# A change to a kernel

A Trainium2 kernel in raw Bass. Each change is traced through the code before it is run; then its result is given, and at the end why.

## The inputs

From the reference program:

~~~python
D_MODEL = 1024
BATCH = 1
SEQ = 256
DEPTH = 2
D_MIX = D_MODEL
GROUP_W = D_MIX // 4
HEAD_DIM = 64
GLA_HEADS = GROUP_W // HEAD_DIM
GLA_GATE_RANK = 16
GLA_GATE_NORMALIZER = 16.0
GLA_CHUNK = 64
FOX_HEADS = GROUP_W // HEAD_DIM
FOX_BLOCK = 128
SSM_HEADS = GROUP_W // HEAD_DIM
SSM_HEAD_DIM = HEAD_DIM
SSM_GROUPS = 2
SSM_STATE = 128
SSM_CONV = 4
SSM_CHUNK = 128
SSM_XBC = GROUP_W + 2 * SSM_GROUPS * SSM_STATE
SC_GROUPS = 4
SC_CONV = 3
D_FF = 2816
EPS = 1e-6
GLA_COLS = 4 * GROUP_W + GLA_GATE_RANK
FOX_COLS = 3 * GROUP_W + FOX_HEADS
SSM_COLS = GROUP_W + SSM_XBC + SSM_HEADS
SC_COLS = 3 * GROUP_W
IN_COLS = GLA_COLS + FOX_COLS + SSM_COLS + SC_COLS
NSA_HEADS = 8
NSA_KV_HEADS = 2
NSA_GROUP = NSA_HEADS // NSA_KV_HEADS
MOBA_HEADS = 8
MIX_WIDTH = (NSA_HEADS + MOBA_HEADS) * HEAD_DIM
ROT_DIM = HEAD_DIM // 4
ROPE_THETA = 500000.0
CMP_LEN = 32
CMP_STRIDE = 16
CMP_HIDDEN = 256
SLC_BLOCK = 64
SLC_TOPN = 16
WINDOW = 512
MOBA_BLOCK = 256
MOBA_TOPK = 3
def setup_inputs(seed=0):
    out = dict(first_inputs(seed))
    for name, value in second_inputs(seed + 1).items():
        if name != "x":
            out[name + "_2"] = value
    return out
def setup_inputs(seed=0):
    import zlib
    import numpy as np
    out = dict(_drawn_inputs(seed))
    spreads = {}
    factors = {'ffn1_norm': 3.231,
     'gla_b_gate': 3.86,
     'gla_norm': 8.0,
     'fox_b_forget': 2.673,
     'fox_q_norm': 6.02,
     'fox_k_norm': 7.46,
     'fox_out_norm': 4.628,
     'ssm_conv_b': 3.214,
     'ssm_norm': 4.972,
     'sc_out_norm': 5.037,
     'ffn2_norm': 5.89,
     'norm_ffn1_2': 8.0,
     'norm_mix_2': 8.0,
     'pos_ck_2': 8.0,
     'pos_cv_2': 18.985,
     'norm_ffn2_2': 8.0,
     'norm_final_2': 7.847}
    for name, (base, spread) in spreads.items():
        noise = np.random.default_rng([zlib.crc32(name.encode()), seed]).standard_normal(out[name].shape)
        drawn = base * np.exp(spread * noise) if base else spread * noise
        out[name] = jnp.asarray(drawn.astype(out[name].dtype))
    for name, factor in factors.items():
        out[name] = (out[name] * factor).astype(out[name].dtype)
    return out
~~~

## The kernel

This version passes the check below. Parts that the changes do not touch are left out, as marked.

~~~python
from contextlib import ExitStack
import numpy as np
import concourse.bass as bass
from concourse import mybir
F32 = mybir.dt.float32
F32R = mybir.dt.float32r
I32 = mybir.dt.int32
ALU = mybir.AluOpType
ACT = mybir.ActivationFunctionType
AX = mybir.AxisListType.X
P = 128
SEQ, D, FF, DEPTH = 256, 1024, 2816, 2
NT = SEQ // P
KD = D // P
GW, HD, H = 256, 64, 4
EPS = 1e-6
NEG = -1e30
SCALE = HD ** -0.5
SLOT = 1024
RING = 6
AHEAD = 4
STEPS = FF // P
FFN_SLOTS = 3 * STEPS
CHUNKS1 = 30
WO_SLOTS = KD
MIX1 = CHUNKS1 - 1 + WO_SLOTS
STAGES1 = CHUNKS1 + WO_SLOTS
NO_SLOT = 7
CMP_SLOTS = 4
CHUNKS = 31
MIX2 = CHUNKS + WO_SLOTS
LAYER1 = 2 * FFN_SLOTS + MIX1
LAYER2 = 2 * FFN_SLOTS + MIX2
N_SLOTS = DEPTH * (LAYER1 + LAYER2)
NCMP = 15
# ... lines 36 to 42 stand in the diff
    assert c != NO_SLOT
    return c - (c > NO_SLOT)
IP_BANK1 = [6, 5, 4, 7] + [6 - m % 2 for m in range(4, CHUNKS1 // 2)]
SCORED1, TURNED1 = {21: 0, 22: 1}, {22: 0, 23: 1}
AFTER1 = {9: (("gla_z", 0),), 15: (("xsT", 3), ("qk_sums", 4)), 16: (("rowsT", 2),),
          17: (("seg0", 0), ("seg1", 1), ("sc0", 7)), 18: (("fox_rq", 2), ("fox_rk", 3)), 19: (("seg2", 0), ("seg3", 1), ("sc1", 4)),
          21: (("ssd_y", 7),), 22: (("fox_o0", 4),), 23: (("fox_o1", 0), ("ssd_sums", 7)),
          24: (("gla_kd", 1), ("gla_att0", 2), ("gla_att1", 3), ("ssd_r", 7)), 25: (("fox_sums", 4),), 26: (("fox_r", 4),),
          27: (("gla_kv", 7),), 29: (("gla_o", 1),), 30: (("gla_sums", 2),), 31: (("gla_r", 2), ("sc_sums", 3)), 32: (("sc_r", 3),)}
BRANCHES = ("ssd", "fox", "gla", "sc")
GAIN_AT = {"gla": 0, "fox": 2, "ssd": 4, "sc": 6}
KSW, Q0, KVC, GATES, VSW, Q1, M0, MV0, M1, M2, M3, CK, MV1, CV = range(14)
FIRST = {KSW: 0, Q0: 2, KVC: 4, GATES: 6, VSW: 7, Q1: 9, M0: 11, MV0: 13, M1: 15, M2: 17, M3: 19, CK: 21, MV1: 25, CV: 27}
LAST = {m: (FIRST[m + 1] if m < CV else CHUNKS) - 1 for m in FIRST}
OF_CHUNK = {c: m for m in FIRST for c in range(FIRST[m], LAST[m] + 1)}
ENDED = {LAST[m] + 1: m for m in FIRST}
ROPED = [KSW, Q0, Q1, M0, M1, M2, M3]
IP_BANK = {KSW: 6, Q0: 4, KVC: 5, GATES: 6, VSW: 5, Q1: 6, M0: 5, MV0: 6, M1: 5, M2: 6, M3: 5, CK: 6, MV1: 5, CV: 0}
ROPE_AT = {LAST[m] + 1 + (m == KSW): m for m in ROPED}
NEIGHBOURS = [i + 8 if i < 8 else i - 8 if i < 16 else i for i in range(32)]
TAKEN = {6: (KVC,), 7: (Q0,), 8: (GATES,), 9: (VSW,), 11: (Q1,), 15: (MV0,), 27: (MV1,)}
PAIRS = 12
SCORED = {8: 0, 10: 1, 11: 2, 12: 3, 13: 4, 14: 5, 15: 6, 16: 7, 17: 8, 19: 9, 21: 10, 25: 11}
TURNED = {c + (5 if p == 10 else 2): p for c, p in SCORED.items()}
WEIGHED = {c + {9: 4, 10: 2, 11: 3}.get(p, 1): p for c, p in TURNED.items()}
HID0_TURNED, KC_DONE, CMP_SCORED, CMP_BACK, CMP_TURNED = 25, 27, 29, 30, 32
HID1_TURNED, VC_DONE, CMP_WEIGHED = CHUNKS, CHUNKS + 1, CHUNKS + 2
SKIPS = {MIX1: (8, 13, 18, 27, 31), MIX2: (4, 13, 19)}
# ... lines 71 to 96 left out
        self.of, self.count, self.fulls = {}, [0] * 8, [0] * 8
    def add(self, name, bank, by_slot=None, times=1):
        self.of[name] = (bank, self.count[bank], self.fulls[bank], by_slot)
# ... lines 100 to 109 left out
    for T in range(NT):
        for half in range(2):
# ... lines 112 to 114 left out
    for T in range(NT):
        for half in range(2):
# ... lines 117 to 202 left out
def build(nc, x_d, xt_d, w_d, gain_d, last_gain_d, par1_d, par2_d, con_d, out_d):
    with ExitStack() as ctx:
        def sb(name, shape, dt=F32):
            return ctx.enter_context(nc.sbuf_tensor(name, shape, dt))
        def sem(name):
            return ctx.enter_context(nc.semaphore(name))
        raw = sb("raw", [P, RING, SLOT])
        whi = sb("whi", [P, RING, SLOT], F32R)
        wlo = sb("wlo", [P, RING, SLOT], F32R)
        x = sb("x", [P, NT, D])
        xs = sb("xs", [P, NT, D])
# ... lines 214 to 227 left out
        stat = sb("stat", [P, 256])
# ... lines 229 to 241 left out
            pass
        def carve(fields):
            part, at = {}, 0
            for name, width in fields:
                if isinstance(width, str):
                    part[name] = part[width]
                else:
                    part[name] = at
                    at += width
            assert at <= MIX_W, at
            return part
        M1_ = carve([
            ("xbcs", 6 * SEQ), ("siluz", 512), ("silug", 512), ("lrT", SEQ), ("rows", 6 * SEQ), ("rsp", SEQ),
            ("FR", SEQ), ("FL", SEQ), ("DL", SEQ), ("DR", SEQ), ("gq", 512), ("gk", 512), ("gates", 3 * 512), ("eb", 512), ("enb", 512),
            ("fqk", 1024), ("fsq", 1024), ("fT", 1024), ("bv", 512), ("xd", 512), ("av", "xd"), ("avs", "lrT"),
            ("Lm", 1536), ("Mt", 1536), ("P", "Lm"), ("pt", "Mt"), ("kdT", "xbcs"), ("attT", "fqk"), ("states", "rows"), ("Y", "gates"),
            ("sq", "fsq"), ("dc", "fT"), ("dy", "Lm"),
            ("dt", 8), ("nm", 8), ("rowsum", 8), ("rl", 8), ("rf", 16), ("ralogx", 1)])
        M2_ = carve([
            ("kx", 1024), ("blk", 960), ("kr", 512), ("qraw", 1024), ("qr", 1024), ("mr", 2048),
            ("vsw", 512), ("mv", 1024), ("gate", 64), ("hidT", 512), ("hid", 128),
            ("hu", 128), ("hk", 64), ("hv", 128), ("hvr", 256), ("kc", 32), ("vcd", 512), ("cs", 256), ("cpT", 256),
            ("P", 2304), ("pt", 1536), ("nm", 8), ("rowsum", 8), ("fac", 8),
            ("cmx", 16), ("cfac", 16)])
        def m1(name, width):
            return mix[:, M1_[name]:M1_[name] + width]
        def m2(name, width):
            return mix[:, M2_[name]:M2_[name] + width]
# ... lines 270 to 275 stand in the diff
        hi_done = sem("hi_done")
        split_done = sem("split_done")
        slot_used = sem("slot_used")
        bank_full = [sem(f"bank_full{b}") for b in range(8)]
        bank_read = [sem(f"bank_read{b}") for b in range(8)]
        sq_done = sem("sq_done")
        ones_set = sem("ones_set")
        thi_done = sem("thi_done")
        lower_done, summed, rooted_done = sem("lower_done"), sem("summed"), sem("rooted_done")
        sg_done = sem("sg_done")
        hf_done = sem("hf_done")
        hhi_done = sem("hhi_done")
        act_own, dve_own = sem("act_own"), sem("dve_own")
        sm_max = sem("sm_max")
        events = {}
        def ev(name):
            if name not in events:
                events[name] = sem(name)
            return events[name]
        def wait_full(eng, L, name):
            b, _, _, by_slot = L.turns.of[name]
            if by_slot is None:
                eng.wait_ge(bank_full[b], L.fulls(name) + 1)
            else:
                eng.wait_ge(slot_used, L.slot0 + (by_slot + 1 + RING))
        def wait_drained(eng, L, name):
            b, k = L.bank(name)
            eng.wait_ge(bank_read[b], k + 2)
# ... lines 304 to 324 left out
        def split_columns(L, n):
            gated = L.blk and 0 <= n - L.gated < 3
            return slice(0, len(GATED_KS[n - L.gated]) * GATED if gated else SLOT)
# ... lines 328 to 354 left out
            if m in (Q0, Q1):
                c = (m == Q1) * 512
                return m2("qr", 1024)[:, c:c + 512]
            c = [M0, M1, M2, M3].index(m) * 512
            return m2("mr", 2048)[:, c:c + 512]
        y_sum = xs[:].rearrange("p t n -> p (t n)")[:, 0:1024]
        last_gain = mix[:, SPARE:SPARE + D]
        layers = [Layer(l, blk) for blk in range(2) for l in range(DEPTH)]
        behind = dict(zip(range(len(layers)), layers[1:]))
        block = ctx.enter_context(nc.Block())
        @block.sync
        def _(sp):
            def snap(value):
                return value if isinstance(value, int) else sp.snap(value)
            def load(L, n, i=0):
                place, uses = L.raw_use(n)
                slot = snap(L.slot0 + n + RING * i)
                last = L.before(n)
                if last in L.whole:
                    free = snap(L.slot0 + (last + 1 + RING))
                    sp.wait_ge(slot_used, free)
                else:
                    free = snap(L.splits(last) + RING * i)
                    sp.wait_ge(split_done, free)
                sp.dma_start(raw[:, place, :], w_d[bass.ds(slot, 1)].rearrange("a p n -> (a p) n")).then_inc(s_raw[place], 16)
            def layer(l, blk):
                L = Layer(l, blk)
# ... lines 382 to 388 stand in the diff
                        if n == 2:
                            for T in range(NT):
                                sp.dma_start(x[:, T, :], x_d[:, T, :]).then_inc(s_x[T], 16)
                with sp.Fori(0, FFN_SLOTS // RING - begun) as i:
                    for n in range(RING):
                        load(L, n, i + begun)
                row = snap(l + 0)
                done = snap(L.slot0 + RING)
                sp.wait_ge(slot_used, done)
                src, width = (par2_d, PAR2_W) if blk else (par1_d, PAR1_W)
                sp.dma_start(par[:, 0:width], src[bass.ds(row, 1)].rearrange("a p n -> (a p) n")).then_inc(s_par, 16)
                for n in range(FFN_SLOTS, FFN_SLOTS + mixer):
                    load(L, n)
                with sp.Fori(0, FFN_SLOTS // RING) as i:
                    for n in range(RING):
                        load(L, FFN_SLOTS + mixer + n, i)
                if L.deep == 2 * DEPTH - 1:
                    mixed = snap(L.slot0 + FFN_SLOTS + mixer + RING)
                    sp.wait_ge(slot_used, mixed)
                    sp.dma_start(last_gain, last_gain_d).then_inc(s_par, 16)
                row = snap(L.deep + 1)
                b, k = L.bank(("norm", 2, KD // 2 - 1))
                used = snap(k + 2)
                sp.wait_ge(bank_read[b], used)
                sp.dma_start(gain[:], gain_d[bass.ds(row, 1)].rearrange("a p n -> (a p) n")).then_inc(s_gain, 16)
            def last_uses(place):
                return (sum(p % RING == place for p in positions(MIX1)) + sum(p % RING == place for p in positions(MIX2))) * DEPTH
            for blk in range(2):
                for l in range(DEPTH):
                    layer(l, blk)
            sp.wait_ge(ev("first_ready"), 2)
            sp.dma_start(out_d[:, 0, :], xs[:, 0, :]).then_inc(s_out, 16)
            sp.wait_ge(ev("left_ready"), 1)
            sp.dma_start(out_d[:, NT - 1, 0:LEFT], xs[:, NT - 1, 0:LEFT]).then_inc(s_out, 16)
            sp.wait_ge(s_out, 3 * 16)
            sp.wait_ge(s_gain, 16 * (2 * DEPTH + 1))
            for place in range(RING):
                sp.wait_ge(s_raw[place], 16 * last_uses(place))
        @block.gpsimd
        def _(pool):
            def split_lo(L, n, i=0):
                place, _ = L.raw_use(n)
                pool.wait_ge(hi_done, L.splits(n) - RING + RING * i)
                cols = split_columns(L, n)
                nc.gpsimd.tensor_tensor(wlo[:, place, cols], raw[:, place, cols], whi[:, place, cols].bitcast(F32), ALU.subtract).then_inc(split_done, 1)
            def lower_half(n, half):
# ... lines 435 to 449 stand in the diff
            for L in layers:
                mixer = MIX2 if L.blk else MIX1
                begun = L.deep == 0
                if begun:
                    for n in range(4, RING):
                        split_lo(L, n)
                with pool.Fori(0, FFN_SLOTS // RING - begun) as i:
                    for n in range(RING):
                        split_lo(L, n, i + begun)
                for n in range(FFN_SLOTS, FFN_SLOTS + mixer):
                    if n not in L.whole:
                        split_lo(L, n)
                with pool.Fori(0, FFN_SLOTS // RING) as i:
                    for n in range(RING):
                        split_lo(L, FFN_SLOTS + mixer + n, i)
            power, v = stat[:, 16:17], stat[:, 24:24 + NT]
            pool.wait_ge(sq_done, 2 * DEPTH * 6 * NT)
            nc.gpsimd.memset(power, -0.5).then_inc(ev("power_set"), 1)
            pool.wait_ge(ev("power_set"), 1)
            for T in range(NT):
                pool.wait_ge(sq_done, 2 * DEPTH * 6 * NT + 2 * T + 2)
                nc.gpsimd.tensor_scalar(v[:, T:T + 1], stat[:, P + T:P + T + 1], stat[:, P + NT + T:P + NT + T + 1], EPS, ALU.add, ALU.add).then_inc(ev("last_mean"), 1)
                pool.wait_ge(ev("last_mean"), T + 1)
                nc.gpsimd.tensor_tensor(stat[:, T:T + 1], v[:, T:T + 1], power, ALU.pow).then_inc(ev("last_root"), 1)
        @block.tensor
        def _(pe):
            def wait_slot(L, n, i=0):
                pe.wait_ge(split_done, L.splits(n) + RING * i)
            def fm_part(L, n, out, ks, w, start, stop, ready=None, wide=False):
                r = L.pos[n] % RING
                for k in ks:
                    both, hi = turned_x(w, k), whi[:, r, k * P:(k + 1) * P]
# ... lines 482 to 488 left out
                for k in ks:
                    lo = wlo[:, r, k * P:(k + 1) * P]
# ... lines 491 to 508 left out
            def root_spread(L, w, name):
                out = claim(pe, L, name)
                pe.wait_ge(ev("root_ready"), 3 * L.deep + w + 1)
                for T in range(NT):
                    mm = pe.transpose(out[:, T * P:(T + 1) * P], stat[:, T:T + 1].to_broadcast([P, P]), ident)
                full(L, name, mm)
            def tm_half(L, n, out, T):
# ... lines 516 to 518 left out
                for k in range(KD):
                    r, c = L.pos[n + k // 4] % RING, (k % 4) * GW
                    hi, lo = whi[:, r, c:c + GW], wlo[:, r, c:c + GW]
# ... lines 522 to 531 left out
            def gated_part(L, j, T, out):
                r = L.pos[L.gated + j] % RING
                for i, k in enumerate(GATED_KS[j]):
                    hi, lo = whi[:, r, i * GATED:(i + 1) * GATED], wlo[:, r, i * GATED:(i + 1) * GATED]
# ... lines 536 to 540 left out
            def acc_part(L, n, ahi, alo, acc, half, T, first, last):
                r = L.pos[n] % RING
                o = (claim(pe, L, acc(T, half)) if first else psum(L, acc(T, half)))[:]
                hi, lo = whi[:, r, half * 512:(half + 1) * 512], wlo[:, r, half * 512:(half + 1) * 512]
# ... lines 545 to 565 left out
                        for T in range(NT):
                            mm = acc_part(L, n, ahi, alo, acc, half, T, False, n == last)
                        if half == 1:
                            mm.then_inc(slot_used, 1)
                            if n == slots[0][0]:
                                x_turned(*next_norm, 0)
            def last_tail(L, slots, acc):
                last = slots[-1][0]
                for n, ahi, alo, inputs_ready in slots:
                    inputs_ready()
                    wait_slot(L, n)
                    for half in range(2):
                        acc_part(L, n, ahi, alo, acc, half, 0, False, n == last)
                for half in range(2):
                    for n, ahi, alo, _ in slots:
                        mm = acc_part(L, n, ahi, alo, acc, half, NT - 1, False, n == last)
                        if half == 1:
                            mm.then_inc(slot_used, 1)
            def x_turned(L, w, half):
                for T in range(NT):
                    updated(pe, L, w, T, half)
                outs = [claim(pe, L, ("norm", w, j)) for j in (2 * half, 2 * half + 1)]
                for j, out in zip((2 * half, 2 * half + 1), outs):
                    for c in range(2):
                        for T in range(NT):
                            k = 2 * j + c
                            mm = pe.transpose(out[:, c * SEQ + T * P:c * SEQ + (T + 1) * P], x[:, T, k * P:(k + 1) * P], ident)
                    full(L, ("norm", w, j), mm)
# ... lines 594 to 610 stand in the diff
                    mm = pe.matmul(out[:, 0:SEQ], wlo[:, n, k * P:(k + 1) * P], thi[:, k, :], start=False, stop=k == KD - 1, skip_group_check=True)
                if half:
                    mm.then_inc(slot_used, 1)
            def first_steps(L):
                for j in range(KD // 2):
                    pe.sem_inc(bank_full[j], 1)
                for half in range(2):
                    for n in range(2):
                        first_half_tile(L, n, half)
                for half in range(2):
                    first_half_tile(L, 2, half)
                pe.wait_ge(s_con, 16)
                root_spread(L, 0, ("R", 0))
                for half in range(2):
                    first_half_tile(L, 3, half)
            def ffn(L, f, next_norm):
                base = f * (FFN_SLOTS + (MIX2 if L.blk else MIX1))
                steps0 = (2 * L.deep + f) * STEPS
                accs = lambda T, half: ("acc", f, T, half)
                def gate_up(n, s, turn, i=0, midway=None, wide=True):
                    b, k = L.bank(("up", f, s))
                    pe.wait_ge(bank_read[b], k + turn + 1)
                    fm_tile(L, base + n, bank[2 * s], i, 2 * f, midway=midway, wide=wide)
                    fm_tile(L, base + n + 1, bank[2 * s + 1], i, 2 * f, wide=wide)
                def h_ready(step, i=0):
                    b, k = L.bank(("up", f, step % 2))
                    pe.wait_ge(bank_read[b], k + step // 2 + 2 + i)
                def down(n, step, i=0, first=False):
# ... lines 639 to 665 left out
            half_rows = lambda h: slice(HD * h, HD * h + HD)
# ... lines 667 to 687 left out
                    fm_tile(L, n, out, w=1, midway=(lambda: root_spread(L, 1, ("R", "mix"))) if c == 2 else None)
                else:
                    fm_tile(L, n, out, ready=(lambda j: wait_drained(pe, L, ("norm", 1, j))) if c == 4 else None)
            def first_mixer(L):
# ... lines 692 to 728 left out
                def segments(heads):
# ... lines 730 to 734 left out
                    for h in heads:
                        rows = slice(32 * h, 32 * h + 4)
                        pe.matmul(out[h][:, 0:SEQ], DL[rows, 0:P], DR[rows, :], start=False, stop=False, skip_group_check=True)
                    for h in heads:
                        rows = slice(32 * h, 32 * h + 4)
# ... lines 740 to 766 left out
                def pair_scores(t):
# ... lines 768 to 773 left out
                    for T, cols in ((0, slice(0, P)), (1, slice(P, 3 * P))):
                        for e in range(2):
                            rows = half_rows(e)
                            pe.matmul(out[e][:, cols], fT[rows, 0, t, T * P:(T + 1) * P], fT[rows, 1, t, 0:(T + 1) * P], start=False, stop=False, skip_group_check=True)
                    for T, cols in ((0, slice(0, P)), (1, slice(P, 3 * P))):
                        for e in range(2):
                            h = 2 * t + e
                            rows = slice(32 * h, 32 * h + 4)
                            mm = pe.matmul(out[e][:, cols], FL[rows, T * P:(T + 1) * P], FR[rows, 0:(T + 1) * P], start=False, stop=(T == 1), skip_group_check=True)
# ... lines 783 to 807 left out
                def gla_scores():
                    out = [claim(pe, L, f"gla_att{e}") for e in range(2)]
                    wait_drained(pe, L, ("ip", GQ))
                    for T in range(NT):
                        for t in range(2):
                            c, tok = (2 * T + t) * P, slice(t * SEQ + T * P, t * SEQ + (T + 1) * P)
# ... lines 814 to 852 left out
                for c in range(2, STAGES1):
# ... lines 854 to 862 left out
                    else:
# ... lines 864 to 868 left out
                        elif c == STAGES1 - 2:
# ... lines 870 to 918 left out
            def second_mixer(L):
                kr, qr, mr = m2("kr", 512), m2("qr", 1024), m2("mr", 2048)
                vsw, mv = m2("vsw", 512), m2("mv", 1024)
                def chunk(c):
# ... lines 923 to 929 left out
                    elif c == FIRST[VSW]:
# ... lines 931 to 933 left out
                    elif c == LAST[VSW]:
                        gated_part(L, 1, 1, out).then_inc(slot_used, 1)
                        gated_part(L, 2, 1, out).then_inc(slot_used, 1)
                    elif m in (MV0, MV1):
                        tm_half(L, FFN_SLOTS + FIRST[m], out, c - FIRST[m])
                    elif m in (CK, CV):
# ... lines 940 to 942 left out
                def compress(c, s, n, out):
# ... lines 944 to 946 left out
                    pe.wait_ge(s_raw[place], 16 * uses + 16)
                    for k in range(4):
                        step = 4 * s + k
                        at, wide = (c * NCT + step) * 2 * NCMP, 32 if step < NCT - 1 else 2 * NCMP
                        mm = pe.matmul(out[32 * k:32 * k + wide, 0:256], m2("blk", 960)[:, at:at + wide], raw[:, place, k * 256:(k + 1) * 256],
                                       start=(s == 0), stop=(s == CMP_SLOTS - 1), skip_group_check=True)
                    mm.then_inc(slot_used, 1)
                def pair_scores(p):
# ... lines 955 to 962 left out
                    for h in range(2):
                        rows = slice(HD * h, HD * h + HD)
                        pe.matmul(out[h][:, 0:P], q[rows, 0:P], k[rows, 0:P], start=True, stop=False, skip_group_check=True)
                    for h in range(2):
                        rows = slice(HD * h, HD * h + HD)
# ... lines 968 to 1043 left out
                for c in range(2, MIX2):
# ... lines 1045 to 1054 left out
                    else:
# ... lines 1056 to 1061 left out
                        elif n < KD - 2:
# ... lines 1063 to 1065 left out
                        elif n == KD - 2:
# ... lines 1067 to 1083 left out
            pe.sem_inc(slot_used, RING)
            pe.wait_ge(ones_set, 1)
            for _ in range(WARM):
# ... lines 1087 to 1092 left out
        def _(act):
            def split_hi(L, n, i=0):
                place, uses = L.raw_use(n)
                act.wait_ge(s_raw[place], 16 * uses + 16 * i + 16)
                act.wait_ge(slot_used, L.slot0 + (L.before(n) + 1 + RING) + RING * i)
                cols = split_columns(L, n)
                nc.scalar.copy(whi[:, place, cols], raw[:, place, cols]).then_inc(hi_done, 1)
            def squares(L, w, half):
                for T in range(NT):
                    updated(act, L, w, T, half)
                    h = slice(half * 512, half * 512 + 512)
                    c = P + NT * half + T
                    nc.scalar.activation(xs[:, T, h], x[:, T, h], ACT.Square, scale=D ** -0.5,
                                     accum_out=stat[:, c:c + 1]).then_inc(sq_done, 1)
            def upper_x(L, w, half):
                for j in (2 * half, 2 * half + 1):
                    wait_full(act, L, ("norm", w, j))
                    for c in range(2):
                        k = 2 * j + c
                        nc.scalar.activation(turned_x(w, k)[:, 0, :], psum(L, ("norm", w, j))[:, c * SEQ:(c + 1) * SEQ], ACT.Copy,
                                             scale=gain_of(L, w, k)).then_inc(thi_done, 1)
            def root_kept(L, name):
                wait_full(act, L, name)
                drained(L, name, nc.scalar.copy(root[:], psum(L, name)[:, 0:SEQ]))
            def norm(L, w, soon):
                if w == 0:
                    act.wait_ge(s_gain, 16 * L.deep + 16)
                upper_x(L, w, 0)
                for n in soon[0:1]:
                    split_hi(L, n)
                squares(L, w, 0)
                for n in soon[1:2]:
                    split_hi(L, n)
                upper_x(L, w, 1)
                squares(L, w, 1)
                for n in soon[2:]:
                    split_hi(L, n)
                split_hi(L, ffn_slot(L, w))
            def first_norm(L):
                act.sem_inc(hi_done, 1)
                act.wait_ge(s_gain, 16)
                for half in range(2):
                    for k in range(4 * half, 4 * half + 4):
                        if k % 2 == 0:
# ... lines 1137 to 1146 stand in the diff
            def normalised(L):
                root_kept(L, ("R", "mix"))
                for j in range(KD // 2):
                    act.wait_ge(ev("rescaled"), 4 * L.deep + j + 1)
                    nc.scalar.copy(thi[:, 2 * j:2 * j + 2, :], psum(L, ("norm", 1, j))[:].rearrange("p (k n) -> p k n", k=2)).then_inc(ev("upper_again"), 1)
                    if j != 2:
                        split_hi(L, FFN_SLOTS + AHEAD + 1 + min(j, 2))
            def ffn(L, f, last=False):
                base = f * (FFN_SLOTS + (MIX2 if L.blk else MIX1))
                steps0 = (2 * L.deep + f) * STEPS
                def lower_kept(s, j, up, i=0):
                    act.wait_ge(slot_used, L.slot0 + (base + up + 1 + RING) + RING * i)
                    nc.scalar.copy(kept[:, s], tiles[s][:, :, SEQ:2 * SEQ]).then_inc(lower_done, 1)
                def step(s, j, between, behind, i=0, at=None):
                    c = s * SEQ if at is None else at
                    act.wait_ge(rooted_done, steps0 + (j + 1) + 2 * i)
                    nc.scalar.activation(kept[:, s, 0, :], tiles[s][:, 0, 0:SEQ], ACT.Silu).then_inc(sg_done, 1)
                    for n in between:
                        split_hi(L, base + n, i)
                    act.wait_ge(hf_done, steps0 + (j + 1) + 2 * i)
                    nc.scalar.copy(hhi[:, c:c + SEQ], tiles[s][:, 1, 0:SEQ]).then_inc(hhi_done, 1)
                    for n in behind:
                        split_hi(L, base + n, i)
                lower_kept(0, 0, 1)
                root_kept(L, ("R", f))
                step(0, 0, (), (5, 6))
                lower_kept(1, 1, 3)
                step(1, 1, (7,), (8, 9))
# ... lines 1175 to 1183 left out
            def first_mixer(L, own):
# ... lines 1185 to 1193 left out
                def with_squares(name, copy, square, done, source, scale=1.0):
                    wait_full(act, L, name)
                    nc.scalar.activation(square, source, ACT.Square).then_inc(done, 1)
                    drained(L, name, nc.scalar.activation(copy, source, ACT.Copy, scale=scale))
# ... lines 1198 to 1200 left out
                def pair_exps(t):
                    act.wait_ge(sm_max, L.l * 2 + (t + 1))
                    for e in range(2):
                        S, pr = psum(L, ("s", t, e)), m1("P", 1536)[:, (2 * t + e) * 384:(2 * t + e + 1) * 384]
                        for T, cols in ((0, slice(0, P)), (1, slice(P, 3 * P))):
                            f = T * 4 + t * 2 + e
                            ins = nc.scalar.activation(pr[:, cols], S[:, cols], ACT.Exp, bias=m1("nm", 8)[:, f:f + 1], accum_out=m1("rowsum", 8)[:, f:f + 1])
# ... lines 1208 to 1213 left out
                for c in range(STAGES1):
# ... lines 1215 to 1246 left out
                    if c == 30:
                        wait_full(act, L, "gla_o")
                        nc.scalar.activation(m1("sq", 1024)[:, 0:512], psum(L, "gla_o")[:], ACT.Square).then_inc(ev("gla_squares"), 1)
# ... lines 1250 to 1262 left out
                    if c == 14:
                        wait_drained(act, L, "gla_z")
                        gb = m1("gates", 1536)[:, 1024:1536]
                        nc.scalar.activation(m1("eb", 512), gb, ACT.Exp, scale=-1.0 / 16)
                        nc.scalar.activation(m1("enb", 512), gb, ACT.Exp, scale=1.0 / 16).then_inc(ev("gla_exp"), 1)
                    if c in SCORED1:
                        pair_exps(SCORED1[c])
                    if c == 23:
                        wait_drained(act, L, "ssd_y")
                        nc.scalar.activation(m1("sq", 1024)[:, 0:512], m1("Y", 1536)[:, 0:512], ACT.Square).then_inc(ev("ssd_squares"), 1)
                    if c == 30:
                        wait_drained(act, L, ("ip", DB))
                        nc.scalar.activation(m1("sq", 1024)[:, 512:1024], m1("dy", 512), ACT.Square).then_inc(ev("sc_squares"), 1)
# ... lines 1276 to 1279 left out
            def second_mixer(L, own):
# ... lines 1281 to 1284 left out
                def taken(m):
# ... lines 1286 to 1293 left out
                    elif m in (Q0, Q1):
# ... lines 1295 to 1297 left out
                    elif m in (GATES, VSW):
                        T = int(m == VSW)
                        nc.scalar.activation(m2("gate", 64)[:, T * 32:T * 32 + 24], out[:, GW:GATED], ACT.Exp, scale=-1.0).then_inc(ev("gates_exp"), 1)
# ... lines 1301 to 1303 left out
                def pair_exps(p):
                    act.wait_ge(sm_max, DEPTH * 2 + L.l * PAIRS + (p + 1))
                    for h in range(2):
                        S = psum(L, ("s", p, h))
                        pr = probs_of(p, h)
                        for T, cols in ((0, slice(0, P)), (1, slice(P, 3 * P))):
                            f = p % 2 * 4 + T * 2 + h
                            ins = nc.scalar.activation(pr[:, cols], S[:, cols], ACT.Exp, bias=m2("nm", 8)[:, f:f + 1],
                                                       accum_out=m2("rowsum", 8)[:, f:f + 1])
                        drained(L, ("s", p, h), ins)
                def pair_normal(p):
                    act.wait_ge(ev("fac_ready"), L.l * PAIRS + (p + 1))
                    for h in range(2):
                        pr = probs_of(p, h)
                        for T, cols in ((0, slice(0, P)), (1, slice(P, 3 * P))):
                            f = p % 2 * 4 + T * 2 + h
                            ins = nc.scalar.activation(pr[:, cols], pr[:, cols], ACT.Copy, scale=m2("fac", 8)[:, f:f + 1])
# ... lines 1321 to 1330 left out
                def hidden_exp(c):
                    act.wait_ge(ev(f"gelu_in{c}"), L.one)
                    part = lambda ap: ap.rearrange("p (t n) -> p t n", n=32)[:, :, 0:2 * NCMP]
                    nc.scalar.activation(part(psum(L, ("hidT", c))[:, 128:192]), part(m2("hu", 128)[:, c * 64:c * 64 + 64]), ACT.Exp,
                                         scale=-2.0 * 0.044715 * (2.0 / np.pi) ** 0.5).then_inc(ev(f"gelu_e{c}"), 1)
                for c in range(MIX2):
# ... lines 1337 to 1350 left out
                    if c - 1 == CMP_BACK:
                        act.wait_ge(ev("cmp_max"), L.one)
                        scores = psum(L, "cmp_s")[:, 0:256]
                        nc.scalar.activation(scores, scores, ACT.Exp, scale=SCALE).then_inc(ev("cmp_exp"), 1)
# ... lines 1355 to 1393 left out
            for T in range(NT):
                for half in range(2):
                    wait_drained(act, end, ("acc", 1, T, half))
                    h, c = slice(half * 512, half * 512 + 512), P + NT * half + T
                    nc.scalar.activation(mix[:, 4096 + 512 * (2 * T + half):4608 + 512 * (2 * T + half)], x[:, T, h], ACT.Square, scale=D ** -0.5, accum_out=stat[:, c:c + 1]).then_inc(sq_done, 1)
                    if (T, half) == (NT - 1, 0):
                        act.wait_ge(ev("last_root"), 1)
                        act.wait_ge(ev("gained"), 2)
                        nc.scalar.activation(xs[:, 0, 512:D], xs[:, 0, 512:D], ACT.Copy, scale=stat[:, 0:1]).then_inc(ev("first_ready"), 1)
            act.wait_ge(ev("last_root"), NT)
            act.wait_ge(ev("gained"), 2 * NT)
            nc.scalar.activation(xs[:, NT - 1, LEFT:D], xs[:, NT - 1, LEFT:D], ACT.Copy, scale=stat[:, NT - 1:NT]).then_inc(ev("right_ready"), 1)
            act.wait_ge(ev("right_ready"), 1)
            nc.scalar.dma_start(out_d[:, NT - 1, LEFT:D], xs[:, NT - 1, LEFT:D]).then_inc(s_out, 16)
        @block.vector
        def _(dve):
# ... lines 1410 to 1428 left out
            def roots(own, squares_done, ready):
                dve.wait_ge(sq_done, squares_done)
                zero, v, t, vh = (bank[7][:, 2 * i:2 * i + NT] for i in range(4))
                y = stat[:, 0:NT]
                own.link(dve.memset(zero, 0.0))
                for T in range(NT):
                    own.step(dve.scalar_tensor_tensor(v[:, T:T + 1], zero[:, 0:1], stat[:, P + T:P + T + 1], stat[:, P + NT + T:P + NT + T + 1],
# ... lines 1436 to 1441 left out
                for step in range(3):
                    own.link(dve.tensor_tensor(t, vh, y, ALU.mult))
                    own.link(dve.tensor_tensor(t, t, y, ALU.mult))
                    if step < 2:
                        own.link(dve.scalar_tensor_tensor(y, t, 1.5, y, ALU.add, ALU.mult))
                dve.scalar_tensor_tensor(y, t, 1.5, y, ALU.add, ALU.mult).then_inc(ready, 1)
            def lower_x(L, w, half):
                for j in (2 * half, 2 * half + 1):
                    dve.wait_ge(thi_done, 28 * L.deep + ((0, 8, 20)[w] + 2 * j + 2))
                    for c in range(2):
                        k = 2 * j + c
                        xhi, xlo = (turned_x(w, k)[:, i, :] for i in range(2))
                        ins = dve.scalar_tensor_tensor(xlo, psum(L, ("norm", w, j))[:, c * SEQ:(c + 1) * SEQ], gain_of(L, w, k),
                                                       xhi.bitcast(F32), ALU.mult, ALU.subtract)
                    if w == 1:
                        ins.then_inc(ev("early_lower"), 1)
                    else:
                        drained(L, ("norm", w, j), ins)
            def add_to_x(L, name, factor, half, tiles=range(NT)):
                for T in tiles:
                    wait_full(dve, L, name(T, half))
                    part = x[:, T, half * 512:(half + 1) * 512]
                    drained(L, name(T, half), dve.scalar_tensor_tensor(part, psum(L, name(T, half))[:], factor, part, ALU.mult, ALU.add))
            def norm(L, own, w, added=None):
                for half in range(2):
                    if added is not None:
                        add_to_x(*added, half)
# ... lines 1469 to 1478 stand in the diff
                    ins.then_inc(ev("first_lower"), 1)
                    if k % 2:
# ... lines 1481 to 1496 stand in the diff
                def scaled(j):
                    out = psum(L, ("norm", 1, j))
                    for c in range(2):
                        part = out[:, c * SEQ:(c + 1) * SEQ]
                        ins = dve.scalar_tensor_tensor(part, part, gain_of(L, 1, 2 * j + c), root[:], ALU.mult, ALU.mult)
                    ins.then_inc(ev("rescaled"), 1)
                def lower(j):
                    dve.wait_ge(ev("upper_again"), 4 * L.deep + j + 1)
                    drained(L, ("norm", 1, j), dve.tensor_tensor(tlo[:, 2 * j:2 * j + 2, :], psum(L, ("norm", 1, j))[:].rearrange("p (k n) -> p k n", k=2),
                                                                 thi[:, 2 * j:2 * j + 2, :].bitcast(F32), ALU.subtract))
                scaled(0)
                for j in range(1, KD // 2):
                    scaled(j)
                    lower(j - 1)
                lower(KD // 2 - 1)
            def rooted(own, L, m):
                out = psum(L, ("ip", m))[:].rearrange("p (t n) -> p t n", t=2)
                own.link(dve.tensor_tensor(out, out, root[:].unsqueeze(1).to_broadcast([P, 2, SEQ]), ALU.mult))
            def ffn(L, f):
                base = f * (FFN_SLOTS + (MIX2 if L.blk else MIX1))
                steps0 = (2 * L.deep + f) * STEPS
                def step(s, j, up, i=0, at=None, wide=True):
                    c = s * SEQ if at is None else at
                    both, gate, h = tiles[s][:, :, 0:SEQ], kept[:, s, 0, :], tiles[s][:, 1, 0:SEQ]
                    if wide:
                        dve.wait_ge(lower_done, (2 * L.deep + f) * (STEPS - 1) + (j + 1) + 2 * i)
                        dve.tensor_tensor(both, both, kept[:, s], ALU.add).then_inc(summed, 1)
# ... lines 1524 to 1532 left out
                    dve.tensor_tensor(hlo[:, c:c + SEQ], h, hhi[:, c:c + SEQ].bitcast(F32), ALU.subtract).then_inc(bank_read[2 * s + 1], 1)
# ... lines 1534 to 1547 left out
            def convolve(own, dst, src, weights, taps):
                for k in reversed(range(taps)):
                    back = taps - 1 - k
                    for t, d in enumerate(dst):
# ... lines 1552 to 1558 left out
                        elif t < len(dst) - 1:
# ... lines 1560 to 1563 left out
            def first_mixer(L, own):
# ... lines 1565 to 1638 left out
                def decayed(h):
                    g, part = h // 2, slice(h * 384, (h + 1) * 384)
# ... lines 1641 to 1646 left out
                def normal(name, i):
                    wait_full(dve, L, name)
                    gain_of_head = p1(("fqg", "fkg")[i])
                    part = slice(i * 512, (i + 1) * 512)
# ... lines 1651 to 1680 left out
                def scaled(b):
                    wait_full(dve, L, f"{b}_r")
                    out = psum(L, f"{b}_r")
                    for t in range(2):
                        part, g = slice(t * SEQ, (t + 1) * SEQ), GAIN_AT[b] + t
# ... lines 1686 to 1689 left out
                def lower(b, hi, lo):
                    own.wait()
                    dve.wait_ge(thi_done, 28 * L.deep + (16 + BRANCHES.index(b) + 1))
                    drained(L, f"{b}_r", dve.tensor_tensor(lo, two(psum(L, f"{b}_r")[:]), hi.bitcast(F32), ALU.subtract))
# ... lines 1694 to 1804 left out
            def second_mixer(L, own):
# ... lines 1806 to 1823 left out
                def pair_factors(p):
                    kind, r = pair_of(p)
                    f = slice(p % 2 * 4, p % 2 * 4 + 4)
# ... lines 1827 to 1840 left out
                def rope_products(m):
# ... lines 1842 to 1848 left out
                    elif m in (Q0, Q1):
# ... lines 1850 to 1903 left out
                def moba_remainders(p):
                    dve.wait_ge(thi_done, 28 * L.deep + (16 + p - 7))
                    hi, lo = (early[1][:, p - 8, i, :] for i in range(2))
                    drained(L, sums_of(p), dve.tensor_tensor(lo, psum(L, sums_of(p))[:, 0:SEQ], hi.bitcast(F32), ALU.subtract))
                def remainders_of_y(i, at, source):
                    dve.wait_ge(ev("y_upper"), L.l * 2 + (i + 1))
                    return dve.tensor_tensor(tlo[:, at:at + 2, :], source.rearrange("p (k n) -> p k n", k=2), thi[:, at:at + 2, :].bitcast(F32),
                                             ALU.subtract)
                for c in range(MIX2):
# ... lines 1913 to 1926 left out
                    if c - 1 == CMP_BACK:
# ... lines 1928 to 1930 left out
                        dve.tensor_tensor(s3, s3, bc(cmx.unsqueeze(2), [P, 16, 16]), ALU.subtract).then_inc(ev("cmp_max"), 1)
# ... lines 1932 to 1976 left out
            for b in range(8):
                dve.sem_inc(bank_read[b], 1)
            dve.sem_inc(split_done, RING)
# ... lines 1980 to 1992 left out
            for T in range(NT):
                for half in range(2):
                    add_to_x(end, acc, 0.5, half, (T,))
                    cols = slice(half * 512, half * 512 + 512)
                    wait_drained(dve, end, acc(T, half))
                    dve.tensor_tensor(xs[:, T, cols], x[:, T, cols], last_gain[:, cols], ALU.mult).then_inc(ev("gained"), 1)
                    if (T, half) == (NT - 1, 0):
                        dve.wait_ge(ev("gained"), 1)
                        dve.wait_ge(ev("last_root"), 1)
                        dve.tensor_scalar(xs[:, 0, 0:512], xs[:, 0, 0:512], stat[:, 0:1], None, ALU.mult).then_inc(ev("first_ready"), 1)
            dve.wait_ge(ev("gained"), 2 * NT)
            dve.wait_ge(ev("last_root"), NT)
            dve.tensor_scalar(xs[:, NT - 1, 0:LEFT], xs[:, NT - 1, 0:LEFT], stat[:, NT - 1:NT], None, ALU.mult).then_inc(ev("left_ready"), 1)
# ... lines 2006 to 2024 left out
    n, T = np.arange(16)[None, None, None, :], np.arange(NT)[None, :, None, None]
# ... lines 2026 to 2052 left out
def scattered(columns):
    out = np.zeros((D, P), np.float32)
# ... lines 2055 to 2073 left out
def second_mixer_slots(w_in, w_ck1, w_cv1, w_out):
    q, kv, gates, moba = np.split(w_in, [512, 1280, 1304], axis=1)
    q = q.reshape(D, 2, 4, HD)
    k_cmp, v_cmp, k_slc, v_slc, k_win, v_win = (kv[:, i * P:(i + 1) * P] for i in range(6))
    fm = lambda w: fm_slot(np.ascontiguousarray(w))
    by_branch = gates.reshape(D, 8, 3).transpose(0, 2, 1).reshape(D, 24)
    heads = [fm(q[:, :, r].reshape(D, P)) for r in range(4)]
# ... lines 2081 to 2083 left out
    gated = [np.zeros((P, SLOT), np.float32) for _ in GATED_KS]
# ... lines 2085 to 2135 left out
def kernel(**inputs):
# ... lines 2137 to 2141 left out
    arrays = {
        "x": np.ascontiguousarray(a["x"][0].reshape(NT, P, D).transpose(1, 0, 2)),
# ... lines 2144 to 2154 left out
    out_d = nc.dram_tensor("out_0_dram", (P, NT, D), F32, kind="ExternalOutput").ap()
    build(nc, *args, out_d)
    result = run_bass_kernel_spmd(nc, [{f"in_{n}_dram": v for n, v in arrays.items()}], core_ids=[0])
    return np.asarray(result.results[0]["out_0_dram"]).transpose(1, 0, 2).reshape(1, SEQ, D)
~~~

## The check

Each version is built for the chip and then run in the instruction-level simulator with its race detector on. The run must end, and the outputs must be finite and agree with the reference within bounds. A version can fail by a data race, a semaphore race, a deadlock, NaN or inf, wrong values, a read of memory that it has not written, or a refusal by the build. The simulator fills memory that was never written with NaN and refuses most reads of bytes that still belong to an earlier tile.

## Change 1, to the kernel above

~~~diff
--- before.py
+++ after.py
@@ -36,7 +36,7 @@
 NCT = 16
 MIX_W = 16600
 SPARE = 8192
-WARM = 10
+WARM = 15
 LEFT = 640
 XBC1, XBC2, XBC0, ROWS, ZG, GG, FQ, FK, GQ, GK, FV, GV, DC, DV, DB = range(CHUNKS1 // 2)
 def slot1(c):
@@ -270,6 +270,7 @@
         xt = mix[:, SPARE:SPARE + KD * SEQ].rearrange("p (k n) -> p k n", k=KD)
         s_x = [sem(f"x_loaded{T}") for T in range(NT)]
         s_xt = [sem(f"xt_loaded{part}") for part in range(3)]
+        s_left = sem("first_left_loaded")
         s_rest = sem("rest_of_con_loaded")
         s_con, s_par, s_gain, s_out = sem("con_loaded"), sem("par_loaded"), sem("gain_loaded"), sem("out_stored")
         s_raw = [sem(f"raw_loaded{i}") for i in range(RING)]
@@ -382,7 +383,10 @@
                 mixer = MIX2 if blk else MIX1
                 begun = L.deep == 0
                 if begun:
-                    for n in range(RING):
+                    for half in range(2):
+                        cols = slice(half * 512, half * 512 + 512)
+                        sp.dma_start(raw[:, 0, cols], w_d[0, :, cols]).then_inc((s_left, s_raw[0])[half], 16)
+                    for n in range(1, RING):
                         load(L, n)
                         if n == 1:
                             sp.dma_start(xt[:, 4:8], xt_d[:, 4:8]).then_inc(s_xt[2], 16)
@@ -435,15 +439,16 @@
                 cols = slice(half * 512, half * 512 + 512)
                 return nc.gpsimd.tensor_tensor(wlo[:, n, cols], raw[:, n, cols], whi[:, n, cols].bitcast(F32), ALU.subtract)
             pool.wait_ge(split_done, RING)
-            pool.wait_ge(s_raw[0], 16)
-            nc.gpsimd.tensor_copy(whi[:, 0, 512:SLOT], raw[:, 0, 512:SLOT]).then_inc(ev("early_hi_right"), 1)
-            for n in range(3):
-                if n == 0:
-                    pool.wait_ge(ev("early_hi_right"), 1)
-                else:
-                    pool.wait_ge(hi_done, n + 1)
-                pool.wait_ge(ev("early_rest"), n + 1)
-                lower_half(n, 1).then_inc(split_done, 1)
+            for half in range(2):
+                cols = slice(half * 512, half * 512 + 512)
+                pool.wait_ge((s_left, s_raw[0])[half], 16)
+                nc.gpsimd.tensor_copy(whi[:, 0, cols], raw[:, 0, cols]).then_inc(ev("first_hi"), 1)
+            for n in range(2):
+                pool.wait_ge(ev("early_rest"), 2 * n + 2)
+                pool.sem_inc(split_done, 1)
+            pool.wait_ge(hi_done, 3)
+            pool.wait_ge(ev("early_rest"), 5)
+            lower_half(2, 1).then_inc(split_done, 1)
             pool.wait_ge(hi_done, 4)
             lower_half(3, 0).then_inc(ev("fourth_rest"), 1)
             lower_half(3, 1).then_inc(split_done, 1)
@@ -594,17 +599,19 @@
             def first_half_tile(L, n, half):
                 out, first = bank[n], half * (KD // 2)
                 if n == 0:
-                    pe.wait_ge(ev(("early_hi", "early_hi_right")[half]), 1)
+                    pe.wait_ge(ev("first_hi"), half + 1)
                 else:
                     pe.wait_ge(hi_done, n + 1)
                 for k in range(first, first + KD // 2):
                     if n == 0:
                         pe.wait_ge(ev("first_lower"), k + 1)
                     pe.matmul(out, whi[:, n, k * P:(k + 1) * P], turned[:, k].rearrange("p c n -> p (c n)"), start=k == 0, stop=False, skip_group_check=True)
-                if half:
+                if n < 2:
+                    pe.wait_ge(ev("early_rest"), 1 + n + 2 * half)
+                elif half:
                     pe.wait_ge(split_done, n + 1 + RING)
-                elif n < 3:
-                    pe.wait_ge(ev("early_rest"), n + 1)
+                elif n == 2:
+                    pe.wait_ge(ev("early_rest"), 5)
                 else:
                     pe.wait_ge(ev("fourth_rest"), 1)
                 for k in range(first, first + KD // 2):
@@ -1137,10 +1144,11 @@
                             act.wait_ge(s_xt[min(k // 2, 2)], 16)
                         nc.scalar.activation(thi[:, k, :], xt[:, k, :], ACT.Copy, scale=gain_of(L, 0, k)).then_inc(thi_done, 1)
                     split_hi(L, 1 + half)
-                act.wait_ge(s_x[0], 16)
-                for half in range(2):
-                    h, c = slice(half * 512, half * 512 + 512), P + NT * half
-                    nc.scalar.activation(xs[:, 0, h], x[:, 0, h], ACT.Square, scale=D ** -0.5, accum_out=stat[:, c:c + 1]).then_inc(sq_done, 1)
+                for T in range(NT):
+                    act.wait_ge(s_x[T], 16)
+                    for half in range(2):
+                        h, c = slice(half * 512, half * 512 + 512), P + NT * half + T
+                        nc.scalar.activation(xs[:, T, h], x[:, T, h], ACT.Square, scale=D ** -0.5, accum_out=stat[:, c:c + 1]).then_inc(sq_done, 1)
                 split_hi(L, 3)
                 split_hi(L, AHEAD)
                 nc.scalar.dma_start(con[:, P:CON_W], con_d[:, P:CON_W]).then_inc(s_rest, 16)
@@ -1469,10 +1477,9 @@
                     lower_x(L, w, half)
                 roots(own, L.deep * (6 * NT) + (w + 1) * 2 * NT, ev("root_ready"))
             def first_norm(L, own):
-                def lower_first(n):
-                    dve.tensor_tensor(wlo[:, n, 0:512], raw[:, n, 0:512], whi[:, n, 0:512].bitcast(F32), ALU.subtract).then_inc(ev("early_rest"), 1)
-                dve.wait_ge(s_raw[0], 16)
-                dve.tensor_copy(whi[:, 0, 0:512], raw[:, 0, 0:512]).then_inc(ev("early_hi"), 1)
+                def lower_first(n, half):
+                    cols = slice(half * 512, half * 512 + 512)
+                    dve.tensor_tensor(wlo[:, n, cols], raw[:, n, cols], whi[:, n, cols].bitcast(F32), ALU.subtract).then_inc(ev("early_rest"), 1)
                 for k in range(KD):
                     dve.wait_ge(thi_done, k + 1)
                     ins = dve.scalar_tensor_tensor(tlo[:, k, :], xt[:, k, :], gain_of(L, 0, k), thi[:, k, :].bitcast(F32), ALU.mult, ALU.subtract)
@@ -1481,16 +1488,15 @@
                         dve.wait_ge(ev("first_lower"), k + 1)
                         dve.sem_inc(bank_read[k // 2], 1)
                     if k == 3:
-                        dve.wait_ge(ev("early_hi"), 1)
-                        lower_first(0)
+                        dve.wait_ge(ev("first_hi"), 1)
+                        lower_first(0, 0)
                         dve.wait_ge(hi_done, 2)
-                        lower_first(1)
+                        lower_first(1, 0)
+                dve.wait_ge(ev("first_hi"), 2)
+                lower_first(0, 1)
+                lower_first(1, 1)
                 dve.wait_ge(hi_done, 3)
-                lower_first(2)
-                dve.wait_ge(s_x[1], 16)
-                for half in range(2):
-                    h, c = slice(half * 512, half * 512 + 512), P + NT * half + 1
-                    dve.scalar_tensor_tensor(xs[:, 1, h], x[:, 1, h], 1.0 / D, x[:, 1, h], ALU.mult, ALU.mult, accum_out=stat[:, c:c + 1]).then_inc(sq_done, 1)
+                lower_first(2, 0)
                 roots(own, 2 * NT, ev("root_ready"))
             def normalised(L):
                 wait_drained(dve, L, ("R", "mix"))
~~~

### Trace

**Step 1. The diff, hunk by hunk.**
- `WARM` goes from 10 to 15.
- New semaphore `s_left`.
- sync: slot 0 is loaded as two 512-column DMAs into `raw[:, 0]`. The left adds 16 to `s_left` and the right adds 16 to `s_raw[0]`; `load` now runs for n = 1..5.
- gpsimd: copies both halves of `raw[:, 0]` to `whi[:, 0]`, counted by `first_hi`. It no longer subtracts for slots 0 and 1; it does `sem_inc(split_done, 1)` after `early_rest` thresholds. Slot 2's right half stays there.
- PE: `first_half_tile` waits on `first_hi` and new `early_rest` counts.
- ACT: squares of both row tiles, four increments of `sq_done`.
- DVE: `lower_first(n, half)` is called five times; the copy and the squares leave.

**Step 2. The two-part load.** `w_d[0, :, cols]` is [128, 512], like `raw[:, 0, cols]`, and the halves are disjoint. Does the final sync wait on `s_raw[0]` lose a count? The right half gives it the 16 that the whole slot gave. The left half is waited for by gpsimd: `pool.wait_ge((s_left, s_raw[0])[half], 16)`. Each half is landed before it is copied.

**Step 3. `first_hi`.** gpsimd's left copy makes 1 and its right copy makes 2. The cores serve their own partitions in order, and completion of an instruction needs all eight, so 2 covers both copies. PE waits `half + 1`. DVE waits 1 before `lower_first(0, 0)` and 2 before `lower_first(0, 1)`. The operands are SBUF on both engines, with `whi` written as F32R as before. These agree.

**Step 4. `early_rest`, in DVE's order.** Count 1 is (0, 0), at k == 3. Count 2 is (1, 0). After k = 7 come count 3 for (0, 1), count 4 for (1, 1) and count 5 for (2, 0).
PE waits `1 + n + 2 * half`: (0,0) 1, (1,0) 2, (0,1) 3, (1,1) 4, and slot 2's left half waits 5. Each wait names exactly the half that PE reads. Slot 2's right half waits `split_done` 9.

**Step 5. `split_done`.** DVE's `dve.sem_inc(split_done, RING)` gives 6. For n = 0 gpsimd runs `pool.wait_ge(ev("early_rest"), 2 * n + 2)`, which is 2, and raises `split_done` to 7. For n = 1 it waits 4 and raises it to 8. It then waits 5 and `hi_done` 3, and slot 2's right half completes at 9. Slot 3 makes 10.
By step 4, count 2 means that the *left* halves of slots 0 and 1 are done. The right half of slot 0 is count 3. So 7 is published before slot 0's `raw` has been fully read. Does anyone use 7?

**Step 6. Who waits for 7.** PE no longer does for slots 0 and 1. The sync engine does, in `load`: `free = snap(L.splits(last) + RING * i)` and `sp.wait_ge(split_done, free)`. The body of `splits` is left out, but printed uses fix it. `pool.wait_ge(hi_done, L.splits(n) - RING + RING * i)` for n = 4 must name ACT's fifth count: the initial `sem_inc(hi_done, 1)`, slots 1, 2, 3, then `AHEAD`. That gives `splits(4)` = 11, so `splits(n)` = n + 7, and the slot before slot 6 in place 0 is slot 0, with a threshold of 7.
In the Fori loop, first trip, `load(L, 0, 0 + begun)` is slot 6 into `raw[:, 0, :]`. Its only wait is `split_done` ≥ 7; the `whole` branch carries no loop index, so it cannot serve this repeated load.

**Step 7. Does another line hold slot 6 back?** Loads 1..5 need thresholds of at most 6, met by the initial increment. The interleaved `x` and `xt` loads are issued by sync itself with no printed wait on DVE. After count 2, DVE still has four `tlo` instructions, k = 4..7, each behind `thi_done`, and only then:
`dve.wait_ge(ev("first_hi"), 2)` / `lower_first(0, 1)`, which reads `raw[:, 0, 512:1024]`.
Meanwhile the sync engine may issue the DMA that writes those bytes. Nothing in the path from `early_rest` 2 through gpsimd's increment to sync includes that read. Sharing the DMA queue with earlier loads orders nothing against DVE. The suspicion stands: write after read, unordered.

**Step 8. gpsimd's own right copy.** It reads `raw[:, 0, 512:1024]` too. The following `pool.sem_inc` is a sequencer operation; the Trainium skill's page on PSUM says such an increment is not a completion signal for earlier engine instructions. The `early_rest` 2 chain covers only `first_hi` 1. This read is unordered against slot 6's DMA as well, though it is likely long done in time.

**Step 9. Slots 1 and 2.** Count 4 covers both halves of slot 1 and, with it, slot 0, so 8 is sound for slot 7's load. Count 5 plus the right-half subtraction covers slot 2. Only value 7 is early. ACT's overwrite of `whi[:, 0]` waits `slot_used`, which PE raises after its half-1 products and their `early_rest` 3 wait, so `whi` and `wlo` are closed.

**Step 10. Squares and deadlock.** ACT writes columns `P + NT * half + T` = 128, 130, 129, 131, four increments in all; `roots(own, 2 * NT, ...)` waits 4. ACT waits `s_x[T]` for each T, so `x` is loaded. `thi_done` 8 depends on ACT, not on the new DVE waits. gpsimd's copies precede its `early_rest` waits, so no cycle appears. `WARM` adds only PE work before the start; its lines are partly left out. Semaphores: `s_left` and `first_hi` replace `early_hi` and `early_hi_right`.

**Step 11. Weighing.** The early 7 is met during the first loads, before anything else. The missing order is structural: DVE's read of `raw[:, 0, 512:1024]` against the slot 6 DMA. Wrong values would need the DMA to land first, behind several queued transfers, which is less certain. A race detector should report the pair first.

Verdict before the run: it fails with a data race (chance of passing: 6 in 100).

### Result

The version failed with a data race.

~~~text
RaceCondition: Single-core race (core 0)
WRITE(raw) without proper synchronization with prior op READ(raw) which is Pool instruction #6, but this WRITE is only synchronized with Pool instructions through #5. The current op is SDMA packets on HWDGE queue of SP (qSPDynamicHW) engines 0,1,2,3,4,5,6,7,8,9,10,11,12,13,14,15 (#10 on engine 0).
Prior Instruction I-909 :  PL TensorCopy wait:S[raw_loaded0]>=16 out=[dt.float32r@whi_set+512:[[6144, 128], [1, 512]]] in=[dt.float32@raw_set+512:[[6144, 128], [1, 512]]]  update:S[first_hi]++1
Current Instruction I-83 :  SP DMACopy out=[dt.float32@raw_set:[[6144, 128], [1, 1024]], R64[SP_bcreg0_lo:SP_bcreg0_hi]] in=[dt.float32@in_w_dram_set:R[SP_tmp_81][[1024, 128], [1, 1024]], R64[SP_bcreg0_lo:SP_bcreg0_hi]] queue=qSPDynamicHW mode=Copy oob_is_err=True cce_op=AluOpType.bypass single_packet=False ant_dge_precooked=True  update:S[raw_loaded0]+=16
~~~

## Trying a fix

Steps 5 to 8 found it. I-909 is the right-half copy, Pool instruction #6; I-83 is slot 6's load, ordered only through Pool #5, the left copy behind `early_rest` 2. A repair can publish `split_done` 7 after count 3, which also covers DVE's right-half read.

~~~diff
--- before.py
+++ after.py
@@ -445,5 +445,5 @@
                 nc.gpsimd.tensor_copy(whi[:, 0, cols], raw[:, 0, cols]).then_inc(ev("first_hi"), 1)
             for n in range(2):
-                pool.wait_ge(ev("early_rest"), 2 * n + 2)
+                pool.wait_ge(ev("early_rest"), n + 3)
                 pool.sem_inc(split_done, 1)
             pool.wait_ge(hi_done, 3)
~~~

Count 3 comes from `lower_first(0, 1)`, issued after `first_hi` 2, so it follows both gpsimd copies and both DVE reads of slot 0. Count 4 still guards slot 1, and the total of `split_done` is unchanged. The later 7 delays only slot 6's load, behind all the first loads, so no wait cycle appears. The remaining risk is a second fault hidden by this early stop, perhaps in left-out lines touched by `WARM` or the moved squares. Chance of passing: 86 in 100.

The patched version passed the check.

The run bears out that `split_done` 7 was published too early, and the detector now passes; the patched version was not run on a chip. Real ordering cures the fault: 7 waits for DVE's last read of slot 0, which itself waits for both Pool copies through `first_hi` 2, and slot 1 keeps threshold 4. Given up is only the overlap of slot 6's load with the work between counts 2 and 3, the Pool copy and the DVE read of the right half included. Both halves' loads, the wider `WARM` and the moved squares stay. The printed code shows no other place to mend.

## Why change 1 failed

A DMA may overwrite a buffer only after every engine's last read of it has completed. The Trainium skill's PSUM page says that the sequencer waits only for dispatch, so `pool.sem_inc(split_done, 1)` vouches for no read by itself; the waits before it must.

Before the change, `lower_half(n, 1).then_inc(split_done, 1)` tied value 7 to a completed Pool read, after a wait for `early_hi_right`.

A chip lacks the same order, so it could overwrite bytes before they are read; the corruption itself was not run.

The trace in hindsight. The verdict before the run was right. Steps 5 to 8 decided it.

Step 11 is false in "A race detector should report the pair first", meaning DVE's read: the message names Pool's copy, found in step 8. The DVE pair is not named, but the code leaves it unordered; the patched version closes it with count 3.

Step 6 inferred the omitted `splits` as n + 7; the reported DMA into `raw` agrees with it. Step 7's "at most 6" for loads 1..5 rests on left-out lines. Step 8's "likely long done in time" was a guess.

To carry over. When a buffer-free count moves from the reading instruction to a standalone `sem_inc`, list every engine that still reads the buffer and check that the waits before the increment cover each one's last read, the issuing engine's own included.
